# A change to a kernel

A Trainium2 kernel in Tile. Each change is traced through the code before it is run; then its result is given, and at the end why.

## The inputs

From the reference program:

~~~python
D_MODEL = 1024
BATCH = 1
SEQ = 2048
DEPTH = 1
D_MIX = D_MODEL
HEAD_DIM = 64
W_A = D_MIX // 4
W_B = D_MIX // 4
W_C = D_MIX - W_A - W_B
N_HEADS_A = W_A // HEAD_DIM
N_Q_HEADS = W_C // HEAD_DIM
GQA_GROUP = 4
N_KV_HEADS = N_Q_HEADS // GQA_GROUP
KV_W = N_KV_HEADS * HEAD_DIM
CHUNK = 128
CONV_WIDTH = 31
CONV_PAD = CONV_WIDTH // 2
WINDOW = 128
BLOCK = 128
N_BUCKETS = 32
MAX_DISTANCE = 128
LN_EPS = 1e-5
NEG_INF = -1e30
DEEPNORM_ALPHA = (2 * DEPTH) ** 0.25
DEEPNORM_BETA = (8 * DEPTH) ** -0.25
SPLITS = (W_A, W_A, W_A,
          W_B, W_B, W_B,
          W_C, KV_W, KV_W, W_C)
D_IN = 3 * W_A + 3 * W_B + 2 * W_C + 2 * KV_W
ATTN_WIDTH = 3 * D_MODEL // 4
N_ATTN_HEADS = ATTN_WIDTH // HEAD_DIM
CONV_WIDTH_2 = D_MODEL - ATTN_WIDTH
MIX_WIDTH = ATTN_WIDTH + CONV_WIDTH_2
IN_WIDTH = 4 * ATTN_WIDTH + 4 * CONV_WIDTH_2
CONV_K = 3
DILATED_PATTERNS = ((128, 1), (512, 4), (2048, 16))
ROPE_THETA = 10000.0
NORM_EPS = 1e-6
_drawn_inputs = setup_inputs
def setup_inputs(seed=0):
    out = dict(first_inputs(seed))
    for name, value in second_inputs(seed + 1).items():
        if name != "x":
            out[name + "_2"] = value
    return out
def setup_inputs(seed=0):
    import zlib
    import numpy as np
    out = dict(_drawn_inputs(seed))
    spreads = {}
    factors = {'gmlp_ln_g': 7.308,
     'gmlp_ln_b': 8.0,
     'b_spatial': 3.601,
     'conv_b': 8.0,
     'conv_ln_g': 6.17,
     'conv_ln_b': 8.0,
     'attn_sink': 64.0,
     'rel_bias': 3.238,
     'norm_pre_g_2': 3.735,
     'norm_post_g_2': 46.444}
    for name, (base, spread) in spreads.items():
        noise = np.random.default_rng([zlib.crc32(name.encode()), seed]).standard_normal(out[name].shape)
        drawn = base * np.exp(spread * noise) if base else spread * noise
        out[name] = __import__('jax').numpy.asarray(drawn.astype(out[name].dtype))
    for name, factor in factors.items():
        out[name] = (out[name] * factor).astype(out[name].dtype)
    return out
~~~

## The kernel

This version passes the check below.

~~~python
import itertools
import math
from contextlib import ExitStack
import numpy as np
import concourse.bass as bass
import concourse.tile as tile
from concourse import mybir
from concourse._compat import with_exitstack
from concourse.masks import make_identity
F = mybir.dt.float32
R = mybir.dt.float32r
AF = mybir.ActivationFunctionType
OP = mybir.AluOpType
AX = mybir.AxisListType
S = 2048
D = 1024
NEG = -1e30
ALPHA = 2.0 ** 0.25
GELU_C = math.sqrt(2.0 / math.pi)
@with_exitstack
def tile_hybrid(
    ctx: ExitStack,
    tc: tile.TileContext,
    x, ln_in_g, ln_in_b, w_in, gmlp_ln_g, gmlp_ln_b, w_spatial, b_spatial, conv_w, conv_b,
    conv_ln_g, conv_ln_b, attn_sink, rel_bias, w_out, post_ln_g, post_ln_b, norm_pre_g_2,
    w_in_2, conv_w_2, w_out_2, norm_post_g_2,
    c_cos, c_sin, c_hot, c_mask1, c_mask23, c_same,
    out,
):
    nc = tc.nc
    x = x[0]
    out = out[0]
    w_in = w_in[0]
    w_out = w_out[0]
    P = ctx.enter_context(tc.tile_pool(name="sb", bufs=1))
    dram = ctx.enter_context(tc.tile_pool(name="dram", bufs=1, space=bass.MemoryType.DRAM))
    psum = ctx.enter_context(tc.tile_pool(name="psum", bufs=1, space=bass.MemoryType.PSUM))
    BANKS = {"A": 3, "B": 2, "C": 2, "D": 1}
    def bank(tag):
        return psum.tile([128, 512], F, tag=tag, name="ps" + tag, bufs=BANKS[tag])
    def big(name, ty=F):
        return P.tile([128, 4096], ty, tag="big", name=name, bufs=10)
    def t2(name, ty=F):
        return P.tile([128, 512], ty, tag="t2", name=name, bufs=7)
    def wt(tag, ty, bufs):
        return P.tile([128, 8, 128], ty, tag=tag, name=tag, bufs=bufs)
    def small(name, shape, bufs=1):
        return P.tile(shape, F, tag=name, name=name, bufs=bufs)
    def dma(dst, src):
        nc.sync.dma_start(dst, src)
    def col(ap, n, name):
        t = small(name, [128, n])
        dma(t, ap.rearrange("(e p) -> p e", p=128))
        return t
    def row(dst, ap):
        n = dst.shape[-1]
        dma(dst, bass.AP(tensor=ap.tensor, offset=ap.offset, ap=[[0, dst.shape[0]], [1, n]]))
    def sub_lo(eng, dst, src, hi):
        eng.tensor_tensor(dst, src, hi.bitcast(F), op=OP.subtract)
    def copy(dst, src, **kw):
        nc.scalar.activation(dst, src, AF.Copy, **kw)
    def transpose4(pt, src):
        for t in range(4):
            nc.tensor.transpose(pt[:, t * 128:t * 128 + 128], src(t), ident)
    ident = small("ident", [128, 128])
    make_identity(nc, ident)
    mhalf = small("mhalf", [128, 4])
    nc.vector.memset(mhalf, -0.5)
    def rsqrt(dst, v, tmp):
        n = v.shape[1]
        nc.gpsimd.tensor_tensor(dst, v, mhalf[:, :n], op=OP.pow)
        nc.vector.tensor_tensor(tmp, dst, dst, op=OP.mult)
        nc.vector.scalar_tensor_tensor(tmp, tmp, -0.5, v, op0=OP.mult, op1=OP.mult)
        nc.vector.scalar_tensor_tensor(dst, tmp, 1.5, dst, op0=OP.add, op1=OP.mult)
    def dt(name, shape):
        return dram.tile(shape, F, name=name)
    d_qhi, d_qlo = dt("d_qhi", [512, S]), dt("d_qlo", [512, S])
    d_khi, d_klo = dt("d_khi", [128, S]), dt("d_klo", [128, S])
    d_v1 = dt("d_v1", [16, 128, 256])
    d_gu = dt("d_gu", [256, S])
    d_sp, d_yb, d_bg = dt("d_sp", [256, S]), dt("d_yb", [256, S]), dt("d_bg", [256, S])
    d_cg = dt("d_cg", [512, S])
    d_x1 = dt("d_x1", [S, D])
    d_q2hi, d_q2lo = dt("d_q2hi", [768, S]), dt("d_q2lo", [768, S])
    d_k2hi, d_k2lo = dt("d_k2hi", [768, S]), dt("d_k2lo", [768, S])
    d_v2, d_v2f = dt("d_v2", [S, 12, 128]), dt("d_v2f", [S, 12, 64])
    d_g2, d_cv2, d_o2 = dt("d_g2", [768, S]), dt("d_cv2", [256, S]), dt("d_o2", [768, S])
    d_bias = dt("d_bias", [128, 4096])
    rstd_s = small("rstd_s", [128, 16])
    nmr_s = small("nmr_s", [128, 16])
    def split_weights(ap):
        raw, hi, lo = wt("wraw", F, 1), wt("whi", R, 3), wt("wlo", R, 3)
        dma(raw, ap.rearrange("(k p) c -> p k c", p=128))
        copy(hi, raw)
        sub_lo(nc.gpsimd, lo, raw, hi)
        return hi, lo
    def group(w, cols, rhs, by_chunk=False):
        n = len(cols)
        if by_chunk:
            wps = [split_weights(w[:, c0:c0 + 128]) for c0 in cols]
        for i in range(4 * n):
            c, e = divmod(i, n) if by_chunk else (i % 4, i // 4)
            if not by_chunk and c == 0:
                wp = split_weights(w[:, cols[e]:cols[e] + 128])
            hi, lo = wps[e] if by_chunk else wp
            xh, xl = rhs[c]
            ps = bank("A")
            for k in range(8):
                nc.tensor.matmul(ps, hi[:, k], xh[:, k], start=k == 0, stop=False)
                nc.tensor.matmul(ps, hi[:, k], xl[:, k], start=False, stop=False)
                nc.tensor.matmul(ps, lo[:, k], xh[:, k], start=False, stop=k == 7)
            yield c, e, slice(c * 512, c * 512 + 512), ps
    def silu2(dst, ps):
        t = t2("t")
        nc.scalar.activation(t, ps, AF.Tanh, scale=0.5)
        nc.vector.scalar_tensor_tensor(dst if dst is not None else t, t, 1.0, ps, op0=OP.add, op1=OP.mult)
        return t
    def gelu2(dst, ps):
        u = t2("u")
        nc.scalar.activation(u, ps, AF.Square)
        nc.vector.tensor_scalar(u, u, 0.044715, 1.0, op0=OP.mult, op1=OP.add)
        nc.vector.tensor_tensor(u, u, ps, op=OP.mult)
        nc.scalar.activation(u, u, AF.Tanh, scale=GELU_C)
        nc.vector.scalar_tensor_tensor(dst, u, 1.0, ps, op0=OP.add, op1=OP.mult)
    def token_norm(tag, chunk, eps, btag):
        st, mv = small(tag + "st", [128, 4, 6], 2), small(tag + "mv", [128, 4, 2], 2)
        ve, tmp, rs = small(tag + "ve", [128, 4], 2), small(tag + "vt", [128, 4], 2), small(tag + "rs", [128, 4], 2)
        pts = []
        for hf in range(2):
            pt = bank(btag)
            for t in range(2):
                for e in range(2):
                    tt = hf * 2 + t
                    nc.tensor.transpose(pt[:, t * 256 + e * 128:t * 256 + e * 128 + 128], chunk[:, e, tt * 128:tt * 128 + 128], ident)
            for t in range(2):
                nc.vector.bn_stats(st[:, hf * 2 + t], pt[:, t * 256:t * 256 + 256])
                nc.vector.bn_aggr(mv[:, hf * 2 + t], st[:, hf * 2 + t])
            pts.append(pt)
        nc.vector.tensor_scalar(ve, mv[:, :, 1], eps, None, op0=OP.add)
        rsqrt(rs, ve, tmp)
        def normed(dst, t):
            nc.vector.tensor_scalar(dst, pts[t // 2][:, (t % 2) * 256:(t % 2) * 256 + 256], mv[:, t, 0:1], rs[:, t:t + 1], op0=OP.subtract, op1=OP.mult)
        return normed
    XT, XC = [], []
    def load_x(c):
        xc = big("xc").rearrange("p (t d) -> p t d", t=4)
        for t in range(4):
            dma(xc[:, t], x[c * 512 + t * 128:c * 512 + t * 128 + 128])
        XC.append(xc)
    load_x(0)
    g_in, b_in = col(ln_in_g, 8, "g_in"), col(ln_in_b, 8, "b_in")
    load_x(1)
    first = group(w_in, (1280, 1408, 2304), XT, True)
    def first_gates():
        for _ in range(3):
            c, e, cs, ps = next(first)
            t = silu2(None, ps)
            dma(d_bg[e * 128:e * 128 + 128, cs] if e < 2 else d_cg[0:128, cs], t)
    for c in range(4):
        xc = XC[c]
        st, mv = small("xst", [128, 4, 2, 6], 2), small("xmv", [128, 4, 2], 2)
        ve, tmp = small("xve", [128, 4], 2), small("xvt", [128, 4], 2)
        cs = slice(c * 4, c * 4 + 4)
        for t in range(4):
            for hf in range(2):
                nc.vector.bn_stats(st[:, t, hf], xc[:, t, hf * 512:hf * 512 + 512])
            nc.vector.bn_aggr(mv[:, t], st[:, t].rearrange("p a b -> p (a b)"))
        nc.vector.tensor_scalar(ve, mv[:, :, 1], 1e-5, None, op0=OP.add)
        rsqrt(rstd_s[:, cs], ve, tmp)
        nc.vector.scalar_tensor_tensor(nmr_s[:, cs], mv[:, :, 0], -1.0, rstd_s[:, cs], op0=OP.mult, op1=OP.mult)
        for t in range(4):
            i = c * 4 + t
            if t % 2:
                nc.vector.tensor_scalar(xc[:, t], xc[:, t], mv[:, t, 0:1], rstd_s[:, i:i + 1], op0=OP.subtract, op1=OP.mult)
            else:
                nc.scalar.activation(xc[:, t], xc[:, t], AF.Identity, bias=nmr_s[:, i:i + 1], scale=rstd_s[:, i:i + 1])
        xh, xl = (big(q, R).rearrange("p (k t) -> p k t", k=8) for q in ("xh", "xl"))
        for d in range(8):
            pt = bank("B")
            transpose4(pt, lambda t: xc[:, t, d * 128:d * 128 + 128])
            u = t2("u")
            nc.vector.tensor_scalar(u, pt, g_in[:, d:d + 1], b_in[:, d:d + 1], op0=OP.mult, op1=OP.add)
            nc.scalar.activation(xh[:, d], pt, AF.Identity, bias=b_in[:, d:d + 1], scale=g_in[:, d:d + 1])
            sub_lo(nc.gpsimd, xl[:, d], u, xh[:, d])
        XT.append((xh, xl))
        if c < 2:
            load_x(c + 2)
        if c:
            first_gates()
    first_gates()
    def glu(e, cs, ps):
        t = t2("t")
        nc.scalar.activation(t, ps, AF.Tanh, scale=0.5)
        nc.vector.scalar_tensor_tensor(y2[:, e, cs], t, 1.0, y2[:, e, cs], op0=OP.add, op1=OP.mult)
    y2 = big("y2").rearrange("p (e t) -> p e t", e=2)
    for c, e, cs, ps in group(w_in, (768, 1024, 896, 1152), XT):
        if e % 2 == 0:
            copy(y2[:, e // 2, cs], ps)
        else:
            glu(e // 2, cs, ps)
    sc = big("scr")
    acc = sc[:, 0:1024].rearrange("p (e t) -> p e t", e=2)
    yn = sc[:, 0:1024].rearrange("p (t c) -> p t c", t=4)
    gvs = [sc[:, 1024 + q * 1024:2048 + q * 1024] for q in range(2)]
    ws = sc[:, 3072:3584]
    bs = sc[:, 3584:3840].rearrange("p (a t) -> p a t", a=2)
    cw_raw = sc[0:31, 3840:4096]
    cwt = small("cwt", [128, 2, 31])
    dma(cw_raw, conv_w[0])
    pt = bank("C")
    for e in range(2):
        nc.tensor.transpose(pt[:, e * 32:e * 32 + 31], cw_raw[:, e * 128:e * 128 + 128], ident[:31, :31])
    nc.vector.tensor_scalar(cwt, pt[:, 0:64].rearrange("p (e k) -> p e k", e=2)[:, :, 0:31], 0.5, None, op0=OP.mult)
    cb, clg, clb = col(conv_b[0], 2, "cb"), col(conv_ln_g[0], 2, "clg"), col(conv_ln_b[0], 2, "clb")
    clg2, clb2 = small("clg2", [128, 2]), small("clb2", [128, 2])
    nc.vector.tensor_scalar(clg2, clg, 0.5, None, op0=OP.mult)
    nc.vector.tensor_scalar(clb2, clb, 0.5, None, op0=OP.mult)
    def conv_steps():
        for c in range(4):
            cs = slice(c * 512, c * 512 + 512)
            for e in range(2):
                nc.vector.tensor_scalar(acc[:, e], y2[:, e, cs], cwt[:, e, 15:16], cb[:, e:e + 1], op0=OP.mult, op1=OP.add)
                for k in range(31):
                    if k == 15:
                        continue
                    a = max(0, 15 - k - c * 512)
                    z = min(512, S + 15 - k - c * 512)
                    o = c * 512 + k - 15
                    if k % 3 == 0:
                        yield
                    nc.vector.scalar_tensor_tensor(acc[:, e, a:z], y2[:, e, o + a:o + z], cwt[:, e, k:k + 1], acc[:, e, a:z], op0=OP.mult, op1=OP.add)
            yield
            normed = token_norm("c", acc, 1e-5, "C")
            yield
            for t in range(4):
                normed(yn[:, t], t)
            for e in range(2):
                pt = bank("C")
                transpose4(pt, lambda t: yn[:, t, e * 128:e * 128 + 128])
                es = slice(e * 128, e * 128 + 128)
                cth, cu, bgt = t2("cth"), t2("cu"), t2("bgt")
                dma(bgt, d_bg[es, cs])
                nc.scalar.activation(cth, pt, AF.Tanh, bias=clb2[:, e:e + 1], scale=clg2[:, e:e + 1])
                nc.vector.tensor_scalar(cu, pt, clg[:, e:e + 1], clb[:, e:e + 1], op0=OP.mult, op1=OP.add)
                nc.vector.scalar_tensor_tensor(cu, cth, 1.0, cu, op0=OP.add, op1=OP.mult)
                nc.gpsimd.tensor_tensor(cu, cu, bgt, op=OP.mult)
                dma(d_yb[es, cs], cu)
                yield
    conv = conv_steps()
    def behind(units, each=1):
        for u in units:
            yield u
            for _ in range(each):
                next(conv, None)
    for q in range(2):
        for c, e, cs, ps in behind(group(w_in, (q * 128, 512 + q * 128), XT, True), 2):
            if e == 0:
                gu = t2("gu")
                gelu2(gu, ps)
            else:
                t = silu2(None, ps)
                nc.vector.tensor_tensor(gu, gu, t, op=OP.mult)
                dma(d_gu[q * 128:q * 128 + 128, cs], gu)
    glg, glb = col(gmlp_ln_g[0], 2, "glg"), col(gmlp_ln_b[0], 2, "glb")
    for h in range(4):
        row(bs[(h % 2) * 64:(h % 2) * 64 + 64, h // 2], b_spatial[0, h])
    wsr = t2("wsr").rearrange("p (h j) -> p h j", h=4)
    dma(wsr, w_spatial[0].rearrange("h i j -> i h j"))
    pt = bank("B")
    transpose4(pt, lambda h: wsr[:, h])
    copy(ws, pt)
    ones = t2("ones")[:, 0:64]
    nc.vector.memset(ones, 1.0)
    pt = bank("D")
    for h in range(4):
        nc.tensor.matmul(pt[(h % 2) * 64:(h % 2) * 64 + 64, h // 2 * 128:h // 2 * 128 + 128], ones, ws[:, h * 128:h * 128 + 128], start=True, stop=True)
    for q in range(2):
        nc.vector.scalar_tensor_tensor(bs[:, q], pt[:, q * 128:q * 128 + 128], glb[:, q:q + 1], bs[:, q], op0=OP.mult, op1=OP.add)
    def put_q(rows, cs, ps):
        hi, lo = t2("qh", R), t2("ql", R)
        copy(hi, ps, scale=0.125)
        nc.vector.scalar_tensor_tensor(lo, ps, 0.125, hi.bitcast(F), op0=OP.mult, op1=OP.subtract)
        dma(d_qhi[rows, cs], hi.bitcast(F))
        dma(d_qlo[rows, cs], lo.bitcast(F))
    for c, e, cs, ps in behind(group(w_in, (256, 384, 1536), XT, True)):
        gv = gvs[c % 2].rearrange("p (e t) -> p e t", e=2)
        if e == 2:
            put_q(slice(0, 128), cs, ps)
            continue
        gelu2(gv[:, e], ps)
        if e == 0:
            continue
        normed = token_norm("g", gv, 4e-5, "B")
        vn = gvs[c % 2].rearrange("p (t c) -> p t c", t=4)
        for t in range(4):
            normed(vn[:, t], t)
        for q in range(2):
            ps2 = bank("D")
            for t in range(4):
                for h in (2 * q, 2 * q + 1):
                    o = ps2[(h % 2) * 64:(h % 2) * 64 + 64, t * 128:t * 128 + 128]
                    nc.tensor.matmul(o, vn[:, t, h * 64:h * 64 + 64], ws[:, h * 128:h * 128 + 128], start=True, stop=True)
            gu, sv = t2("gu"), t2("sv")
            dma(gu, d_gu[q * 128:q * 128 + 128, cs])
            nc.vector.scalar_tensor_tensor(
                sv.rearrange("p (t i) -> p t i", t=4), ps2.rearrange("p (t i) -> p t i", t=4), glg[:, q:q + 1],
                bs[:, q].unsqueeze(1).to_broadcast([128, 4, 128]), op0=OP.mult, op1=OP.add)
            nc.gpsimd.tensor_tensor(sv, sv, gu, op=OP.mult)
            dma(d_sp[q * 128:q * 128 + 128, cs], sv)
    for c, e, cs, ps in behind(group(w_in, (1664, 1792, 1920), XT), 2):
        put_q(slice(128 + e * 128, 256 + e * 128), cs, ps)
    for c, e, cs, ps in behind(group(w_in, (2048, 2176), XT), 2):
        if e == 0:
            hi, lo = t2("kh", R), t2("kl", R)
            copy(hi, ps)
            sub_lo(nc.vector, lo, ps, hi)
            dma(d_khi[:, cs], hi.bitcast(F))
            dma(d_klo[:, cs], lo.bitcast(F))
        else:
            vf = t2("vf")
            copy(vf, ps)
            pt = bank("B")
            transpose4(pt, lambda t: vf[:, t * 128:t * 128 + 128])
            for q in range(2):
                vt = t2("vt1", R)
                src = pt[:, q * 256:q * 256 + 256].rearrange("p (v d) -> p v d", v=4)
                v4 = vt.rearrange("p (v d) -> p v d", v=4)
                copy(v4[:, :, 64:128], src)
                sub_lo(nc.vector, v4[:, :, 0:64], src, v4[:, :, 64:128])
                dst = d_v1[4 * c + 2 * q:4 * c + 2 * q + 2].rearrange("t p d -> p t d")
                dma(dst, vt.rearrange("p (t d) -> p t d", t=2).bitcast(F))
    relx = small("relx", [33, 8])
    nc.vector.memset(relx, NEG)
    dma(relx[0:32], rel_bias)
    hot = t2("hot")[0:33]
    dma(hot, c_hot)
    for h in range(8):
        rb, bv = t2("rb")[0:33, 0:128], t2("bv")
        nc.vector.tensor_copy(rb, relx[:, h:h + 1].to_broadcast([33, 128]))
        pb = bank("D")
        nc.tensor.matmul(pb, rb, hot, start=True, stop=True)
        nc.vector.tensor_copy(bv, pb)
        dma(d_bias[:, h * 512:h * 512 + 512], bv)
    def last_gates(n):
        for _ in range(n):
            c, e, cs, ps = next(last)
            t = silu2(None, ps)
            dma(d_cg[128 + e * 128:256 + e * 128, cs], t)
    last = behind(group(w_in, (2432, 2560, 2688), XT, True), 2)
    last_gates(6)
    for _ in conv:
        pass
    wo = [], []
    def split_wout(dst, raw, w, hf):
        raw = raw.rearrange("p (k c) -> p k c", k=8)
        hi, lo = (big(q, R).rearrange("p (k c) -> p k c", k=8) for q in ("woh", "wol"))
        src = w[:, hf * 512:hf * 512 + 512].rearrange("(k p) c -> p k c", p=128)
        for j in range(4):
            js = slice(2 * j, 2 * j + 2)
            dma(raw[:, js], src[:, js])
            copy(hi[:, js], raw[:, js])
            sub_lo(nc.vector if j % 2 else nc.gpsimd, lo[:, js], raw[:, js], hi[:, js])
        dst[0].append(hi)
        dst[1].append(lo)
    def out_proj(hf, mh, ml, wo, tag):
        ps = bank(tag)
        hi, lo = wo[0][hf], wo[1][hf]
        for k in range(8):
            nc.tensor.matmul(ps, mh[:, k], hi[:, k], start=k == 0, stop=False)
            nc.tensor.matmul(ps, mh[:, k], lo[:, k], start=False, stop=False)
            nc.tensor.matmul(ps, ml[:, k], hi[:, k], start=False, stop=k == 7)
        return ps
    T = [big("arena%d" % i) for i in range(6)]
    bias = T[0][:, 0:3072].rearrange("p (h k) -> p h k", h=8)
    ag, ab, pg, pb = T[0][:, 3072:4096], T[1][:, 3072:4096], T[5][:, 2048:3072], T[5][:, 3072:4096]
    XR = [T[5][:, 0:1024], T[5][:, 1024:2048], T[2][:, 3072:4096]]
    dma(bias, bass.AP(tensor=d_bias.tensor, offset=d_bias.offset + 127, ap=[[4095, 128], [512, 8], [1, 384]]))
    sink = small("sink", [128, 8])
    row(sink, attn_sink[0])
    def band(b):
        k0, k1 = max(b - 1, 0), min(b + 1, 15)
        return k0, k1 - k0 + 1
    def attn_load(b):
        k0, nk = band(b)
        n = nk * 128
        bsl, kw = slice(b * 128, b * 128 + 128), slice(k0 * 128, k0 * 128 + n)
        A = T[3 + b % 2]
        Y = A[:, 0:1024].rearrange("p (h t) -> p h t", h=8)
        XX = A[:, 1024:1792].rearrange("p (v t) -> p v t", v=2)
        KL = A[:, 1792:2176]
        for kv in range(2):
            hr, lr = slice(kv * 64, kv * 64 + 64), slice((1 - kv) * 64, (1 - kv) * 64 + 64)
            qs = slice(kv * 256, kv * 256 + 256)
            dma(Y[hr, 4 * kv:4 * kv + 4], d_qhi[qs, bsl].rearrange("(h d) t -> d h t", d=64))
            dma(Y[lr, 4 * kv:4 * kv + 4], d_qlo[qs, bsl].rearrange("(h d) t -> d h t", d=64))
            dma(XX[kv * 64:kv * 64 + 64, :, :n], d_khi[:, kw].rearrange("(v d) t -> d v t", d=64))
        dma(KL[:, :n], d_klo[:, kw])
        return Y.bitcast(R), XX.bitcast(R), KL.bitcast(R)
    def val_load(b):
        k0, nk = band(b)
        bsl = slice(b * 128, b * 128 + 128)
        A = T[3 + b % 2]
        V = A[:, 2176:2944].rearrange("p (t d) -> p t d", t=3)
        cg, sy = A[:, 2944:3456], A[:, 3456:3968].rearrange("p (e t) -> p e t", e=4)
        dma(V[:, :nk], d_v1[k0:k0 + nk].rearrange("t p d -> p t d"))
        dma(cg.rearrange("p (e t) -> p e t", e=4), d_cg[:, bsl].rearrange("(e p) t -> p e t", p=128))
        dma(sy[:, 0:2], d_sp[:, bsl].rearrange("(e p) t -> p e t", p=128))
        dma(sy[:, 2:4], d_yb[:, bsl].rearrange("(e p) t -> p e t", p=128))
        return V.bitcast(R), cg, sy
    def scores1(b, loaded):
        k0, nk = band(b)
        n, ko = nk * 128, (k0 - (b - 1)) * 128
        Y, XX, KL = loaded
        s = T[1 + b % 2][:, 0:3072].rearrange("p (h k) -> p h k", h=8)
        m, dn, es = small("m", [128, 8], 2), small("dn", [128, 8], 2), small("es", [128, 8], 2)
        for h in range(8):
            kv = h // 4
            hr = slice(kv * 64, kv * 64 + 64)
            ps = bank("A")
            nc.tensor.matmul(ps[:, :n], Y[:, h], XX[:, kv, :n], start=True, stop=False)
            nc.tensor.matmul(ps[:, :n], Y[hr, h], KL[hr, :n], start=False, stop=True)
            nc.vector.tensor_tensor_reduce(
                out=s[:, h, :n], in0=ps[:, :n], in1=bias[:, h, ko:ko + n], scale=1.0, scalar=-3e38,
                op0=OP.add, op1=OP.max, accum_out=m[:, h:h + 1])
        for q in range(2):
            g = slice(4 * q, 4 * q + 4)
            nc.vector.tensor_tensor(m[:, g], m[:, g], sink[:, g], op=OP.max)
            nc.vector.tensor_tensor(es[:, g], sink[:, g], m[:, g], op=OP.subtract)
            nc.vector.tensor_scalar(m[:, g], m[:, g], -1.0, None, op0=OP.mult)
            for h in range(4 * q, 4 * q + 4):
                nc.scalar.activation(s[:, h, :n], s[:, h, :n], AF.Exp, bias=m[:, h:h + 1], accum_out=dn[:, h:h + 1])
            nc.scalar.activation(es[:, g], es[:, g], AF.Exp)
            nc.vector.tensor_tensor(dn[:, g], dn[:, g], es[:, g], op=OP.add)
            nc.vector.reciprocal(dn[:, g], dn[:, g])
            for h in range(4 * q, 4 * q + 4):
                nc.gpsimd.tensor_scalar(s[:, h, :n], s[:, h, :n], dn[:, h:h + 1], 1.0, op0=OP.mult, op1=OP.mult)
        return s
    def values1(b, s, loaded):
        k0, nk = band(b)
        V, cg, sy = loaded
        mh, ml = wt("whi", R, 3), wt("wlo", R, 3)
        mix = t2("mix")
        for kv in range(2):
            po = bank("D")
            for kt in range(nk):
                pt = bank("B")
                transpose4(pt, lambda g: s[:, 4 * kv + g, kt * 128:kt * 128 + 128])
                th, tl = t2("pTh", R), t2("pTl", R)
                copy(th, pt)
                sub_lo(nc.vector, tl, pt, th)
                vv = V[:, kt, kv * 128:kv * 128 + 128]
                nc.tensor.matmul(po, vv, th, start=kt == 0, stop=False)
                nc.tensor.matmul(po, vv, tl, start=False, stop=kt == nk - 1)
            ot = t2("ot")[0:64].rearrange("p (a b t) -> p a b t", a=2, b=2)
            p4 = po.rearrange("p (a b t) -> p a b t", a=2, b=2)
            copy(ot, p4[64:128])
            for pr in range(2):
                nc.vector.tensor_tensor(mix[pr * 64:pr * 64 + 64, kv * 256:kv * 256 + 256].rearrange("p (a t) -> p a t", a=2), p4[0:64, :, pr], ot[:, :, pr], op=OP.add)
        nc.vector.tensor_tensor(mix, mix, cg, op=OP.mult)
        for q, sc_, src in ((0, 0.25, sy), (1, 0.5, mix.rearrange("p (e t) -> p e t", e=4))):
            qs = slice(4 * q, 4 * q + 4)
            copy(mh[:, qs], src, scale=sc_)
            nc.vector.scalar_tensor_tensor(ml[:, qs], src, sc_, mh[:, qs].bitcast(F), op0=OP.mult, op1=OP.subtract)
        return mh, ml
    def output1(b, mixed):
        bsl = slice(b * 128, b * 128 + 128)
        xr = XR[b % 3]
        st, mv, sm = small("ost", [128, 2, 6], 2), small("omv", [128, 2], 2), small("osm", [128, 4], 2)
        for hf in range(2):
            ps = out_proj(hf, *mixed, wo, "C")
            hs = slice(hf * 512, hf * 512 + 512)
            nc.vector.tensor_tensor(xr[:, hs], xr[:, hs], ps, op=OP.add)
            nc.vector.bn_stats(st[:, hf], xr[:, hs])
        nc.vector.bn_aggr(mv, st.rearrange("p a b -> p (a b)"))
        nc.vector.tensor_scalar(sm[:, 0:1], mv[:, 1:2], 1e-5, None, op0=OP.add)
        rsqrt(sm[:, 1:2], sm[:, 0:1], sm[:, 2:3])
        nc.vector.tensor_scalar(xr, xr, mv[:, 0:1], sm[:, 1:2], op0=OP.subtract, op1=OP.mult)
        nc.gpsimd.tensor_tensor(xr, xr, pg, op=OP.mult)
        nc.gpsimd.tensor_tensor(xr, xr, pb, op=OP.add)
        dma(d_x1[bsl], xr)
    def residual(b):
        xr = XR[b % 3]
        dma(xr, x[b * 128:b * 128 + 128])
        nc.scalar.activation(xr, xr, AF.Identity, bias=nmr_s[:, b:b + 1], scale=rstd_s[:, b:b + 1])
        nc.gpsimd.tensor_tensor(xr, xr, ag, op=OP.mult)
        nc.gpsimd.tensor_tensor(xr, xr, ab, op=OP.add)
    qk = attn_load(0)
    s_next = scores1(0, qk)
    vv_next = val_load(0)
    qk = attn_load(1)
    last_gates(2)
    split_wout(wo, T[2], w_out, 0)
    last_gates(4)
    split_wout(wo, T[5], w_out, 1)
    row(ag, ln_in_g)
    row(ab, ln_in_b)
    row(pg, post_ln_g[0])
    row(pb, post_ln_b[0])
    nc.vector.tensor_scalar(ag, ag, ALPHA, None, op0=OP.mult)
    nc.vector.tensor_scalar(ab, ab, ALPHA, None, op0=OP.mult)
    def r4(t):
        return t.rearrange("p (r i) -> p r i", r=4)
    def at(t, rs, w):
        return t[rs].rearrange("p (r i) -> p r i", r=4)[:, :, 128 * w:128 * w + 128]
    g2 = col(norm_pre_g_2, 8, "g2")
    HT = []
    def norm2(w):
        xc = big("xc2").rearrange("p (r d) -> p r d", r=4)
        src = d_x1[w * 512:w * 512 + 512].rearrange("(p r) d -> p r d", r=4)
        for r in range(4):
            dma(xc[:, r], src[:, r])
        hh, hl = (big(q, R).rearrange("p (k t) -> p k t", k=8) for q in ("hh", "hl"))
        ms, mq = small("ms", [128, 4], 2), small("mq", [128, 4, 2], 2)
        rs, tmp = small("hrs", [128, 4], 2), small("hvt", [128, 4], 2)
        for t in range(4):
            for q in range(2):
                nc.scalar.activation(hh[:, 2 * t + q], xc[:, t, q * 512:q * 512 + 512], AF.Square, accum_out=mq[:, t, q:q + 1])
        nc.vector.tensor_tensor(ms, mq[:, :, 0], mq[:, :, 1], op=OP.add)
        nc.vector.tensor_scalar(ms, ms, 1.0 / D, 1e-6, op0=OP.mult, op1=OP.add)
        rsqrt(rs, ms, tmp)
        for t in range(4):
            nc.vector.tensor_scalar(xc[:, t], xc[:, t], rs[:, t:t + 1], None, op0=OP.mult)
        for d in range(8):
            pt = bank("B")
            transpose4(pt, lambda t: xc[:, t, d * 128:d * 128 + 128])
            copy(hh[:, d], pt, scale=g2[:, d:d + 1])
            nc.vector.scalar_tensor_tensor(hl[:, d], pt, g2[:, d:d + 1], hh[:, d].bitcast(F), op0=OP.mult, op1=OP.subtract)
        HT.append((hh, hl))
    def gates2(cols):
        for w, e, _, ps in group(w_in_2, cols, HT, True):
            t = silu2(None, ps)
            r0 = cols[e] - 2304
            dma(at(d_g2, slice(r0, r0 + 128), w), r4(t))
            yield
    def ahead(gen, n):
        for _ in range(n):
            next(gen)
    mixed = None
    for b in range(17):
        s_now, vals = s_next, vv_next
        if b < 15:
            s_next = scores1(b + 1, qk)
            vv_next = val_load(b + 1)
            if b < 14:
                qk = attn_load(b + 2)
        if b < 16:
            residual(b)
        if b:
            output1(b - 1, mixed)
        if b < 16:
            mixed = values1(b, s_now, vals)
        if b == 15:
            norm2(0)
    gates = gates2((2304, 2432, 2560))
    norm2(1)
    ahead(gates, 3)
    norm2(2)
    ahead(gates, 3)
    norm2(3)
    ahead(gates, 6)
    cs_t = big("cs").rearrange("p (q t) -> p q t", q=2)
    dma(cs_t[:, 0], c_cos)
    dma(cs_t[:, 1], c_sin)
    rw2 = big("rope").rearrange("p (n t) -> p n t", n=8)
    step = 0
    for j in range(3):
        for c0, sc_, dhi, dlo in ((0, 0.125, d_q2hi, d_q2lo), (768, 1.0, d_k2hi, d_k2lo)):
            for w, e, ws, ps in group(w_in_2, (c0 + j * 256, c0 + j * 256 + 128), HT):
                sw, tt = rw2[:, step % 4], rw2[:, 4 + step % 4]
                step += 1
                hi, lo = t2("rhi", R), t2("rlo", R)
                for q in range(4):
                    copy(sw[(q ^ 1) * 32:(q ^ 1) * 32 + 32], ps[q * 32:q * 32 + 32])
                nc.vector.tensor_tensor(tt, ps, cs_t[:, 0, ws], op=OP.mult)
                nc.gpsimd.tensor_tensor(sw, sw, cs_t[:, 1, ws], op=OP.mult)
                nc.vector.tensor_tensor(tt, tt, sw, op=OP.add)
                copy(hi, tt, scale=sc_)
                nc.vector.scalar_tensor_tensor(lo, tt, sc_, hi.bitcast(F), op0=OP.mult, op1=OP.subtract)
                rsl = slice(j * 256 + e * 128, j * 256 + e * 128 + 128)
                dma(at(dhi, rsl, w), r4(hi).bitcast(F))
                dma(at(dlo, rsl, w), r4(lo).bitcast(F))
        for w, e, ws, ps in group(w_in_2, (1536 + j * 256, 1664 + j * 256), HT):
            vf = t2("vf")
            copy(vf, ps)
            pt = bank("B")
            transpose4(pt, lambda r: vf[:, r * 128:r * 128 + 128])
            vt = t2("vt2f")
            copy(vt, pt)
            dma(d_v2f[w * 512:w * 512 + 512, 4 * j + 2 * e:4 * j + 2 * e + 2].rearrange("(p r) h d -> p r h d", r=4), vt.rearrange("p (r h d) -> p r h d", r=4, h=2))
            for q in range(2):
                vt = t2("vt2", R)
                src = pt[:, q * 256:q * 256 + 256].rearrange("p (v d) -> p v d", v=4)
                v4 = vt.rearrange("p (v d) -> p v d", v=4)
                copy(v4[:, :, 64:128], src)
                sub_lo(nc.vector, v4[:, :, 0:64], src, v4[:, :, 64:128])
                dst = d_v2[w * 512:w * 512 + 512, 4 * j + 2 * e:4 * j + 2 * e + 2].rearrange("(p r) h d -> p r h d", r=4)[:, 2 * q:2 * q + 2]
                dma(dst, vt.rearrange("p (r h d) -> p r h d", r=2, h=2).bitcast(F))
    cw2, cw2r = small("cw2", [128, 2, 3]), t2("cw2r")[0:3, 0:256]
    dma(cw2r, conv_w_2)
    pt = bank("B")
    for e in range(2):
        nc.tensor.transpose(pt[:, e * 4:e * 4 + 3], cw2r[:, e * 128:e * 128 + 128], ident[:3, :3])
    nc.vector.tensor_copy(cw2, pt[:, 0:8].rearrange("p (e k) -> p e k", e=2)[:, :, 0:3])
    for j in range(2):
        u = big("u2").rearrange("p (k t) -> p k t", k=8)
        o = 3072 + j * 128
        for w, e, _, ps in group(w_in_2, (o, o + 512), HT):
            us = u[:, 2:6, 128 * w:128 * w + 128]
            if e == 0:
                copy(us, r4(ps))
            else:
                nc.vector.tensor_tensor(us, us, r4(ps), op=OP.mult)
        nc.vector.memset(u[:, 0:2, 0:1], 0.0)
        nc.vector.tensor_copy(u[:, 0:2, 1:512], u[:, 4:6, 0:511])
        for k in range(4):
            nc.vector.tensor_scalar(u[:, k], u[:, k], cw2[:, j, 0:1], None, op0=OP.mult)
            for i in (1, 2):
                nc.vector.scalar_tensor_tensor(u[:, k], u[:, k + i], cw2[:, j, i:i + 1], u[:, k], op0=OP.mult, op1=OP.add)
        for w, e, _, ps in group(w_in_2, (o + 256, o + 768), HT):
            ys = u[:, 0:4, 128 * w:128 * w + 128]
            if e == 0:
                nc.vector.tensor_tensor(ys, ys, r4(ps), op=OP.mult)
            else:
                t = silu2(None, ps)
                nc.vector.tensor_tensor(ys, ys, r4(t), op=OP.mult)
        dma(d_cv2[j * 128:j * 128 + 128], u[:, 0:4].rearrange("p r i -> p (r i)"))
    for _ in gates2((2688, 2816, 2944)):
        pass
    cst = wt("wraw", F, 1).rearrange("p a b -> p (a b)")
    mask1, same, dm, mask23 = cst[:, 0:256], cst[:, 256:384], cst[:, 384:388], cst[:, 512:1024]
    dma(mask1, c_mask1)
    dma(mask23, c_mask23)
    dma(cst[:, 256:388], c_same)
    YN, ZZ, VV = big("YN", R), big("ZZ", R), big("VV", R)
    VB = VV[:, 0:2048].rearrange("p (n d) -> p n d", n=16)
    split1 = VV[:, 2048:3072], VV[:, 3072:4096]
    VC = {}
    PA, PB = big("PA"), big("PB")
    P1 = [PA[:, 0:2048], PA[:, 2048:4096], PB[:, 0:2048]]
    gp2, rp2 = PB[:, 2048:3072], PB[:, 3072:4096]
    PC = [big("PC%d" % i) for i in range(3)]
    sums_t = wt("whi", F, 3).rearrange("p a b -> p (a b)")
    heads = {}
    def load_qk(h):
        hs = slice(h * 64, h * 64 + 64)
        odd = h % 2
        hr, lr = slice(odd * 64, odd * 64 + 64), slice(64 - odd * 64, 128 - odd * 64)
        YX = big("YX", R)
        Yp, Xp = YX[:, 0:2048], YX[:, 2048:4096]
        Yn, Zp = YN[:, odd * 2048:odd * 2048 + 2048], ZZ[:, (h // 2 % 2) * 2048:(h // 2 % 2) * 2048 + 2048]
        dma(Yp[hr].bitcast(F), d_q2hi[hs])
        dma(Yp[lr].bitcast(F), d_q2lo[hs])
        if not odd:
            dma(Zp.bitcast(F), d_k2lo[h * 64:h * 64 + 128])
        dma(Xp[0:64].bitcast(F), d_k2hi[hs])
        dma(Xp[64:128].bitcast(F), d_k2hi[hs])
        nc.vector.tensor_copy(Yn.rearrange("p (b r i) -> p b r i", r=4, i=32), Yp.bitcast(F).rearrange("p (r b i) -> p b r i", r=4, i=32))
        heads[h] = (Yp, Xp, Yn, Zp[hr], hr)
    def load_vc(h):
        VC[h] = wt("wlo", F, 3).rearrange("p a (b d) -> p (a b) d", b=2)
        for r in range(4):
            dma(VC[h][:, r * 4:r * 4 + 4], d_v2f[:, h].rearrange("(w p r) d -> r p w d", r=4, p=128)[r])
    def load_vb(h):
        for r in range(4):
            dma(VB[r * 32:r * 32 + 32].bitcast(F), d_v2[:, h].rearrange("(b i r) d -> r i b d", r=4, i=32)[r])
    tags = itertools.cycle('BBD')
    def exchange(dst, src):
        Z, C = small("Z", [128, 4, 2, 4], 2), small("C", [128, 4, 2, 4], 2)
        nc.vector.tensor_tensor(Z, src.unsqueeze(1).to_broadcast([128, 4, 2, 4]), dm.unsqueeze(2).unsqueeze(3).to_broadcast([128, 4, 2, 4]), op=OP.mult)
        pe = bank("D")[:, 0:32]
        nc.tensor.matmul(pe, same, Z.rearrange("p r w b -> p (r w b)"), start=True, stop=True)
        nc.vector.tensor_tensor(C, pe.rearrange("p (r w b) -> p r w b", r=4, w=2), dm.unsqueeze(1).unsqueeze(2).to_broadcast([128, 4, 2, 4]), op=OP.mult)
        nc.vector.tensor_reduce(dst, C, op=OP.add, axis=AX.X)
    class Unit:
        def __init__(self, u):
            self.u = u
            self.h, self.half = divmod(u, 2)
            self.w0 = 2 * self.half
            self.p1 = P1[u % 3].rearrange("p (b k) -> p b k", b=8)
            self.po = {}
        def pc(self, r, w):
            n0 = 128 * self.w0 + 128
            n, o = (n0, r * n0) if w == self.w0 else (n0 + 128, 4 * n0 + r * (n0 + 128))
            return PC[self.u % 3][:, o:o + n]
        def own1(self, i):
            return 0 if 8 * self.half + i else 128
        def score1(self, i):
            if i == 0:
                self.X1, self.X2 = small("X1", [128, 2, 8], 3), small("X2", [128, 2, 8], 3)
            Yp, Xp, Yn, Zp, hr = heads[self.h]
            X4, Z4 = (t.rearrange("p (r b i) -> p b r i", r=4, i=32) for t in (Xp, Zp))
            b = 8 * self.half + i
            ps = bank("A")
            t0 = 0 if b else 1
            n = (2 - t0) * 128
            bsl = slice(b * 128, b * 128 + 128)
            ks = slice(b - 1 + t0, b + 1)
            nc.tensor.matmul(ps[:, :n], Yn[:, bsl], X4[:, ks], start=True, stop=False)
            nc.tensor.matmul(ps[:, :n], Yn[hr, bsl], Z4[:, ks], start=False, stop=True)
            nc.vector.tensor_tensor_reduce(
                out=self.p1[:, i, t0 * 128:256], in0=ps[:, :n], in1=mask1[:, t0 * 128:256], scale=1.0, scalar=-3e38,
                op0=OP.add, op1=OP.max, accum_out=self.X1[:, 0, i:i + 1])
        def score2(self, i):
            Yp, Xp, Yn, Zp, hr = heads[self.h]
            w, r = self.w0 + i // 4, i % 4
            ps = bank("A")
            n = 128 * w + 128
            qs = slice(r * 512 + w * 128, r * 512 + w * 128 + 128)
            nc.tensor.matmul(ps[:, :n], Yp[:, qs], Xp[:, r * 512:r * 512 + n], start=True, stop=False)
            nc.tensor.matmul(ps[:, :n], Yp[hr, qs], Zp[:, r * 512:r * 512 + n], start=False, stop=True)
            k = r * 2 + i // 4
            nc.vector.tensor_tensor_reduce(
                out=self.pc(r, w), in0=ps[:, :n], in1=mask23[:, 512 - n:512], scale=1.0, scalar=-3e38,
                op0=OP.add, op1=OP.max, accum_out=self.X2[:, 0, k:k + 1])
        def maxima(self):
            M, nm = small("M", [128, 8], 2), small("nm", [128, 2, 8], 3)
            self.nm = nm
            exchange(M.rearrange("p (r w) -> p r w", r=4), self.X1[:, 0].rearrange("p (w b) -> p w b", b=4))
            nc.vector.tensor_tensor(M, M, self.X2[:, 0], op=OP.max)
            nc.vector.tensor_scalar(nm[:, 1], M, -1.0, None, op0=OP.mult)
            exchange(nm[:, 0].rearrange("p (w b) -> p b w", b=4), nm[:, 1].rearrange("p (r w) -> p w r", r=4))
        def exp1(self, i):
            v = self.p1[:, i, self.own1(i):256]
            nc.scalar.activation(v, v, AF.Exp, bias=self.nm[:, 0, i:i + 1], accum_out=self.X1[:, 1, i:i + 1])
        def exp2(self, i):
            w, r = self.w0 + i // 4, i % 4
            k = r * 2 + i // 4
            v = self.pc(r, w)
            nc.scalar.activation(v, v, AF.Exp, bias=self.nm[:, 1, k:k + 1], accum_out=self.X2[:, 1, k:k + 1])
        def put1(self, w):
            wl = 4 * (w - self.w0)
            po = self.po[w] = bank("C")
            th, tl = split1 if w % 2 == 0 else (wt(q, R, 3).rearrange("p a b -> p (a b)") for q in ("whi", "wlo"))
            for j, blk in enumerate((((0, 1), (1, 0), (2, 1), (3, 0)), ((1, 1), (2, 0), (3, 1), (0, 0)))):
                if w == 0 and j:
                    blk = blk[:3]
                pt = bank(next(tags))
                for i, (b, own) in enumerate(blk):
                    nc.tensor.transpose(pt[:, i * 128:i * 128 + 128], self.p1[:, wl + b, own * 128:own * 128 + 128], ident)
                n = len(blk) * 128
                js = slice(j * 512, j * 512 + n)
                copy(th[:, js], pt[:, :n])
                sub_lo(nc.vector, tl[:, js], pt[:, :n], th[:, js])
                yield
            p4 = po.rearrange("p (r b i) -> p r b i", r=4, b=4)
            def products(kb, src, b0, nb):
                for T_ in (th, tl):
                    rhs = T_[:, src:src + nb * 128].rearrange("p (b r i) -> p r b i", b=nb, r=4)
                    nc.tensor.matmul(p4[:, :, b0:b0 + nb], VB[:, 4 * w + kb], rhs, start=kb == 0 and T_ is th, stop=False)
            products(0, 0, 0, 2)
            products(2, 256, 2, 2)
            products(1, 512, 1, 2)
            if w:
                products(-1, 896, 0, 1)
            products(3, 768, 3, 1)
            yield
        def put2(self, w):
            po = self.po[w]
            blocks = [(r, kb) for r in range(4) for kb in range(w + 1)]
            for j in range(w + 1):
                pt = bank(next(tags))
                for i, (r, kb) in enumerate(blocks[4 * j:4 * j + 4]):
                    nc.tensor.transpose(pt[:, i * 128:i * 128 + 128], self.pc(r, w)[:, kb * 128:kb * 128 + 128], ident)
                th = t2("pT")
                copy(th, pt)
                for i, (r, kb) in enumerate(blocks[4 * j:4 * j + 4]):
                    nc.tensor.matmul(po[0:64, r * 128:r * 128 + 128], VC[self.h][:, r * 4 + kb], th[:, i * 128:i * 128 + 128], start=False, stop=j == w and i == 3)
                if j == w:
                    nc.tensor.matmul(po[64:128, 0:2], ident[0:1, 64:128], ident[0:1, 0:2], start=False, stop=True)
                yield
            ot = sums_t[0:64, (w % 2) * 512:(w % 2) * 512 + 512]
            copy(ot, po[64:128])
            nc.vector.tensor_tensor(ot, po[0:64], ot, op=OP.add)
            dma(at(d_o2, slice(self.h * 64, self.h * 64 + 64), w), r4(ot))
            yield
        def sums(self):
            h, half, w0 = self.h, self.half, self.w0
            if h % 2 == 0:
                den[half] = small("den%d" % half, [128, 2, 8], 2)
            dn = den[half][:, h % 2]
            exchange(dn.rearrange("p (r w) -> p r w", r=4), self.X1[:, 1].rearrange("p (w b) -> p w b", b=4))
            nc.vector.tensor_tensor(dn, dn, self.X2[:, 1], op=OP.add)
            if h % 2 == 0:
                return
            nc.vector.reciprocal(den[half], den[half])
            pt = bank("D")
            nc.tensor.transpose(pt[0:16, 0:128], den[half].rearrange("p h k -> p (h k)"), ident)
            rt = small("rt", [16, 128])
            copy(rt, pt[0:16, 0:128])
            d_rd = dt("d_rd%d" % self.u, [16, 128])
            dma(d_rd, rt)
            for q in range(2):
                dma(rp2[q * 64:q * 64 + 64], bass.AP(tensor=d_rd.tensor, offset=d_rd.offset + q * 1024, ap=[[0, 64], [1, 1024]]))
            es = slice((h - 1) * 64, h * 64 + 64)
            gsl = d_g2[es].rearrange("p (r i) -> p r i", r=4)[:, :, w0 * 128:w0 * 128 + 256]
            g4 = gp2.rearrange("p (r i) -> p r i", r=4)
            dma(g4, gsl)
            nc.gpsimd.tensor_tensor(gp2, gp2, rp2, op=OP.mult)
            dma(gsl, g4)
    den = {}
    events = []
    def at_time(t, f, *a):
        events.append((t, len(events), f, a))
    LAG, DEL = 0.4, 0.2
    for u in range(24):
        U = Unit(u)
        n0 = 128 * U.w0 + 128
        cols = [1024, 1024, 4 * n0, 4 * (n0 + 128)]
        tot = float(sum(cols))
        ends = np.cumsum([0] + cols) / tot
        for q in range(4):
            a, d = ends[q], (ends[q + 1] - ends[q])
            for i in range(4):
                k = (q % 2) * 4 + i
                at_time(u - 1 + a + d * i / 4, U.score1 if q < 2 else U.score2, k)
                at_time(u + DEL + a + d * i / 4, U.exp1 if q < 2 else U.exp2, k)
            w = U.w0 + q % 2
            gen = U.put1(w) if q < 2 else U.put2(w)
            n = 3 if q < 2 else w + 2
            for i in range(n):
                at_time(u + DEL + a + d + LAG + d * i / n * 0.999, next, gen, None)
        at_time(u + DEL - 0.0001, U.maxima)
        at_time(u + DEL + 1.1, U.sums)
    for h in range(12):
        at_time(2 * h - 2.5 if h else -2, load_qk, h)
        at_time(2 * h - 0.44 + LAG + DEL if h else -0.2, load_vb, h)
        at_time(2 * h + LAG + DEL + 0.365 if h else -0.4, load_vc, h)
    wo2 = [], []
    fin = {}
    def load_wout2(hf):
        split_wout(wo2, big("wor"), w_out_2, hf)
    def load_gain():
        fin["g"] = wt("wraw", F, 1).rearrange("p a b -> p (a b)")
        row(fin["g"], norm_post_g_2)
    def load_out2(w):
        xr = big("xr2").rearrange("p (r d) -> p r d", r=4)
        mx = big("mx").rearrange("p (e r t) -> p e r t", e=8, r=4)
        gt = big("gt")[:, 0:3072].rearrange("p (e r t) -> p e r t", e=6, r=4)
        for e in range(2):
            dma(mx[:, 6 + e], at(d_cv2, slice(e * 128, e * 128 + 128), w))
        for e in range(5):
            es = slice(e * 128, e * 128 + 128)
            dma(mx[:, e], at(d_o2, es, w))
            dma(gt[:, e], at(d_g2, es, w))
        es = slice(640, 768)
        dma(mx[:, 5], at(d_o2, es, w))
        dma(gt[:, 5], at(d_g2, es, w))
        for r in range(4):
            dma(xr[:, r], d_x1[w * 512:w * 512 + 512].rearrange("(p r) d -> p r d", r=4)[:, r])
        fin[w] = xr, mx, gt
    def out2(w, r):
        xr, mx, gt = fin[w]
        gp = fin["g"]
        nc.gpsimd.tensor_tensor(mx[:, 0:6, r], mx[:, 0:6, r], gt[:, :, r], op=OP.mult)
        mh, ml = wt("whi", R, 3), wt("wlo", R, 3)
        copy(mh, mx[:, :, r], scale=0.5)
        nc.vector.scalar_tensor_tensor(ml, mx[:, :, r], 0.5, mh.bitcast(F), op0=OP.mult, op1=OP.subtract)
        sm, sv = small("fsm", [128, 2], 2), small("fsv", [128, 4], 2)
        pss = []
        for hf in range(2):
            ps = out_proj(hf, mh, ml, wo2, "AC"[hf])
            nc.scalar.activation(t2("junk"), ps, AF.Square, accum_out=sm[:, hf:hf + 1])
            pss.append(ps)
        nc.vector.tensor_tensor(sv[:, 0:1], sm[:, 0:1], sm[:, 1:2], op=OP.add)
        nc.vector.tensor_scalar(sv[:, 0:1], sv[:, 0:1], 1.0 / D, 1e-6, op0=OP.mult, op1=OP.add)
        rsqrt(sv[:, 1:2], sv[:, 0:1], sv[:, 2:3])
        for hf in range(2):
            hsl = slice(hf * 512, hf * 512 + 512)
            yo = t2("yo")
            nc.vector.scalar_tensor_tensor(yo, pss[hf], sv[:, 1:2], gp[:, hsl], op0=OP.mult, op1=OP.mult)
            nc.gpsimd.tensor_tensor(xr[:, r, hsl], xr[:, r, hsl], yo, op=OP.add)
        dma(out[w * 512:w * 512 + 512].rearrange("(p r) d -> p r d", r=4)[:, r], xr[:, r])
    at_time(22.2, load_wout2, 0)
    at_time(23.05, load_wout2, 1)
    at_time(23.4, load_gain)
    at_time(23.41, load_out2, 0)
    at_time(23.9, load_out2, 1)
    for w in range(4):
        if w > 1:
            at_time(25 + w - 1.4, load_out2, w)
        for r in range(4):
            at_time(25 + w + 0.25 * r, out2, w, r)
    for t, _, f, a in sorted(events, key=lambda e: e[:2]):
        f(*a)
def _consts():
    f = np.float32
    w, r, p = np.meshgrid(np.arange(4), np.arange(4), np.arange(128), indexing="ij")
    t = (512 * w + 4 * p + r).reshape(-1)
    inv = (f(10000.0) ** (-np.arange(32, dtype=f) * f(2.0) / f(64))).astype(f)
    ang = (t.astype(f)[None, :] * inv[:, None]).astype(f).astype(np.float64)
    cos, sin = np.cos(ang).astype(f), np.sin(ang).astype(f)
    cos = np.concatenate([cos] * 4, 0)
    sin = np.concatenate([-sin, sin, -sin, sin], 0)
    rel = np.arange(512) - 255
    n = np.abs(rel)
    large = 8 + np.array([sum(a * a >= 64 * 2 ** k for k in range(1, 64)) for a in n])
    bucket = np.where(rel > 0, 16, 0) + np.where(n < 8, n, np.minimum(large, 15))
    hot = np.zeros((33, 512), f)
    hot[bucket, np.arange(512)] = 1.0
    hot[:, n > 128] = 0.0
    hot[32, n > 128] = 1.0
    tq = np.arange(128)[:, None]
    o, r, i = np.meshgrid(np.arange(2), np.arange(4), np.arange(32), indexing="ij")
    dist = 4 * (tq % 32) + tq // 32 - (128 * (o - 1) + 4 * i + r).reshape(1, -1)
    mask1 = np.where((dist >= 0) & (dist <= 128), 0.0, NEG).astype(f)
    dist = tq - (np.arange(512)[None, :] - 384)
    mult = ((dist >= 0) & (dist <= 128)).astype(int) + ((dist >= 0) & (dist % 4 == 0))
    mask23 = np.where(mult == 0, NEG, np.where(mult == 2, math.log(2.0), 0.0)).astype(f)
    q = np.arange(128)[:, None]
    same = q % 32 == np.arange(128)[None, :] % 32
    d = np.arange(4)[None, :] == q // 32
    same = np.concatenate([same, d], 1).astype(f)
    return {"c_cos": cos, "c_sin": sin, "c_hot": hot, "c_mask1": mask1, "c_mask23": mask23, "c_same": same}
_INS = ['x', 'ln_in_g', 'ln_in_b', 'w_in', 'gmlp_ln_g', 'gmlp_ln_b', 'w_spatial', 'b_spatial', 'conv_w', 'conv_b',
        'conv_ln_g', 'conv_ln_b', 'attn_sink', 'rel_bias', 'w_out', 'post_ln_g', 'post_ln_b', 'norm_pre_g_2',
        'w_in_2', 'conv_w_2', 'w_out_2', 'norm_post_g_2']
_CONSTS = ['c_cos', 'c_sin', 'c_hot', 'c_mask1', 'c_mask23', 'c_same']
_OUTS = [((1, 2048, 1024), 'float32')]
def _build(inputs):
    import concourse.bacc as _bacc
    import concourse.tile as _tile
    nc = _bacc.Bacc("TRN2", target_bir_lowering=False, num_devices=1)
    arrays, args = {}, []
    given = dict(inputs)
    given.update(_consts())
    for name in _INS + _CONSTS:
        a = np.ascontiguousarray(given[name])
        arrays[f"in_{name}_dram"] = a
        args.append(nc.dram_tensor(f"in_{name}_dram", a.shape, mybir.dt.from_np(a.dtype), kind="ExternalInput").ap())
    for i, (shape, dtype) in enumerate(_OUTS):
        args.append(nc.dram_tensor(f"out_{i}_dram", shape, mybir.dt.from_np(np.dtype(dtype)), kind="ExternalOutput").ap())
    with _tile.TileContext(nc) as tc:
        tile_hybrid(tc, *args)
    return nc, arrays
def kernel(**inputs):
    from concourse.bass_utils import run_bass_kernel_spmd as _run
    nc, arrays = _build(inputs)
    r = _run(nc, [arrays], core_ids=[0])
    return r.results[0]["out_0_dram"]
~~~

## The check

Each version is built for the chip and then run in the instruction-level simulator with its race detector on. The run must end, and the outputs must be finite and agree with the reference within bounds. A version can fail by a data race, a semaphore race, a deadlock, NaN or inf, wrong values, a read of memory that it has not written, or a refusal by the build. The simulator fills memory that was never written with NaN and refuses most reads of bytes that still belong to an earlier tile. Tile gives a tile its slot at its first write; tiles of one tag take their slots in the order in which the code first writes them, while other ready work may be reordered; a deadlock over slots is found when the kernel is built.

## Change 1, to the kernel above

~~~diff
--- before.py
+++ after.py
@@ -801,7 +801,7 @@
     events = []
     def at_time(t, f, *a):
         events.append((t, len(events), f, a))
-    LAG, DEL = 0.4, 0.2
+    LAG, DEL = -0.2, 0.5
     for u in range(24):
         U = Unit(u)
         n0 = 128 * U.w0 + 128
@@ -873,13 +873,14 @@
     at_time(22.2, load_wout2, 0)
     at_time(23.05, load_wout2, 1)
     at_time(23.4, load_gain)
-    at_time(23.41, load_out2, 0)
-    at_time(23.9, load_out2, 1)
+    late = LAG + DEL
+    at_time(23.21 + late, load_out2, 0)
+    at_time(23.7 + late, load_out2, 1)
     for w in range(4):
         if w > 1:
-            at_time(25 + w - 1.4, load_out2, w)
+            at_time(24.8 + late + w - 1.4, load_out2, w)
         for r in range(4):
-            at_time(25 + w + 0.25 * r, out2, w, r)
+            at_time(24.8 + late + w + 0.25 * r, out2, w, r)
     for t, _, f, a in sorted(events, key=lambda e: e[:2]):
         f(*a)
 def _consts():
~~~

### Trace

1. The diff, hunk by hunk.
 - `LAG, DEL = -0.2, 0.5` replaces `0.4, 0.2`. It moves every `exp1`/`exp2`, `put1`/`put2`, `maxima`, `sums`, `load_vb` and `load_vc` event. Touched: P1/PC regions, VV, tag `wlo`, PSUM tags B/C/D, `d_o2`, `d_g2`.
 - `late = LAG + DEL` equals 0.3 (was 0.6). `load_out2` for w=0,1 moves to 23.51 and 24.0; later loads and `out2` move by +0.1. Touched: `big`, `whi`, `wlo`.

2. Event times. The list is sorted by time and the functions run in that order, so time sets program order. For half 0, `cols` = 1024, 1024, 512, 1024; the total is 3584 and `ends` = 0, .2857, .5714, .7143, 1. For half 1, `cols` = 1024, 1024, 1536, 2048 and `ends` = 0, .1818, .3636, .6364, 1.

3. Are the maxima ready? Unit u's scores run from u-1 to about u-.07. `maxima` is at u+.4999 and the first `exp1` at u+.5. X1, X2 and nm are written before use. Closed.

4. Does `put1` still follow `exp1`? Unit 0, q=0: `exp1` is at .500, .571, .643, .714 for blocks 0 to 3. `put1(0)` steps at .5+.2857-.2 = .586, then .681 and .776. Its first step transposes `((0, 1), (1, 0), (2, 1), (3, 0))`, which includes blocks 2 and 3. At .586 only blocks 0 and 1 have been exponentiated, so blocks 2 and 3 are read as raw scores. Dependencies follow program order, so the in-place Exp is held behind the read (a WAR edge) and nothing races.

5. Same question for `put2`. Unit 0, q=2: its first step is at .5+.7143-.2 = 1.014, while `exp2` for w=0 starts at 1.071. All four blocks are read raw. Middle trip, u=11 (half 1), q=3: `put2` starts at 12.300; `exp2` for that w runs 12.136, 12.227, 12.318, 12.409, so r=2,3 are still raw then. Its j=0 step takes `blocks[0:4]`, all r=0, but j=2 and j=3 come at 12.445 and later, after the Exps. Short groups are thus hit harder than long ones.

6. What is in a raw score? `score1` adds `mask1`, which holds NEG = -1e30 above the diagonal, and `score2` adds `mask23` likewise. Block (2, own 1) is a diagonal block, so raw -1e30 entries reach the transpose, `th`, and the product with VB. The product is finite, of order 1e30 times V. `d_o2` then holds values near 1e30.

7. Do these stay finite downstream? `out2` multiplies by the gate and reciprocal, scales by 0.5 and projects: values remain far above 1e19 in ordinary rows. Then `nc.scalar.activation(t2("junk"), ps, AF.Square, accum_out=...)` squares them; the Trainium skill gives ScalarE FP32 compute, so about 1e55 becomes inf. In `rsqrt`, inf to the power -0.5 is 0, and `tmp * -0.5 * v` is 0 times inf, which is NaN. That reaches `out`.

8. Does `load_out2(0)` see final gates? Unit 22's `sums` is at 22+.5+1.1 = 23.6 and rewrites `d_g2` rows 640 to 767 for w=0,1. `load_out2(0)` at 23.51 reads `gt[:, 5]` before that: the gate lacks its reciprocal. A second, finite error. `load_out2(1)` at 24.0 follows 23.6; unit 23's `sums` at 24.6 precedes the load of w=2 at 25.7.

9. VB and VC. `load_vb(h)` at 2h-.14 follows unit 2h-1's last `put1` step, about 2h-.215, and precedes the next use at 2h+.776. `load_vc(h)` at 2h+.665 follows the last `put2` step near 2h+.59 and precedes 2h+1.014. Closed.

10. Slots. Tag C has 2 banks: unit 0's `po[0]` ends at 1.16 and `po[1]` at 1.49; the third is first written about 1.60. `big`: `load_out2(2)` at 25.7 precedes `out2(0, 3)` at 25.85, whose operands already have slots, so it can drain. `load_gain` waits on `cst`, last read by `sums` at 24.6, which needs nothing from it. No cycle appears.

11. Weighing. The raw scores in step 4 are certain on every schedule, and their -1e30 masks overflow in Square. The stale gate of step 8 is also certain but only finite. No race, slot cycle or refusal appears, so the forecast is non-finite output.

Verdict before the run: it produces NaN or inf (chance of passing: 2 in 100).

### Result

The version produced NaN or inf.

~~~text
NonfiniteError: dt.float32@psA_18541_set:[[512, 128], [1, 512]]_acted has 65536 nonfinite elements, 100%
~~~

## Trying a fix

Steps 4 to 7 found it: negative `LAG`. In `out2`, `Square` reads bank `psA`, the message's 128 by 512 tile; all 65536 nonfinite elements are likely its squared values. Step 8's stale gate comes from `DEL` 0.5. Puts must follow Exps, and `sums` must precede `load_out2(0)`.

~~~diff
--- before.py
+++ after.py
@@ -802,5 +802,5 @@
     def at_time(t, f, *a):
         events.append((t, len(events), f, a))
-    LAG, DEL = -0.2, 0.5
+    LAG, DEL = 0.1, 0.2
     for u in range(24):
         U = Unit(u)
~~~

The sum stays 0.3, so every put, load and `out2` keeps its changed time. Each put starts at least 0.1 after its group's Exps end. Unit 22's `sums` moves to 23.3, before `load_out2(0)` at 23.51; unit 23's, at 24.3, precedes 25.7. Unit 22 stores `d_o2` for w=0 by 23.09. The 10 `big` slots and the single D bank remain a small risk, since Exps and puts interleave anew. Chance of passing: 91 in 100.

The patched version passed the check.

The pass, in the simulator alone and not on a chip, shows the patch cures the fault, with both values of the line changed together. The stale gate is misattributed in "comes from `DEL` 0.5": `DEL` cancels between `sums` (22+`DEL`+1.1) and `load_out2(0)` (23.21+`LAG`+`DEL`), so `LAG` must exceed -0.11. The sum 0.3 and a shorter `LAG` stay; the larger `DEL` is given up.

## Why change 1 failed

`exp1`/`exp2` rewrite scores in place, and `put1`/`put2` transpose them. Only event time orders the two, because `sorted(events, ...)` fixes program order and Tile keeps dependencies in that order. By the code, d/4+`LAG` must be positive for each `put1` and for `put2(0)`, whose first steps read all four blocks of the group; the shortest d, .1429 for `put2(0)`, sets `LAG` above -0.036. A `put2` of a later w has more slack, since its first step reads only the first rows r. `LAG` = 0.4 met this before. The gate's rule is `LAG` above -0.11. A chip would compute the same wrong program (not run).

The trace in hindsight. The forecast was right and the cause is the real one. Step 4 decided it, with steps 6 and 7 carrying the masks to Square. The message stops at the activation, so the later NaN through `rsqrt` is not shown by the run, and step 7's magnitude was an estimate.

Step 10 is false in "`po[0]` ends at 1.16": `put2(0)` has two steps, at 1.014 and 1.014+.1429·.999/2 = 1.086, and the last read is at 1.086. The conclusion about tag C stands. Step 1's "every" is too wide: for h=0 the `if h else` branches leave `load_vb` at -0.2 and `load_vc` at -0.4, so step 9's formulas hold for h of 1 and more; both h=0 loads still precede their first uses.

Step 8's stale gate is real in the failing code (23.51 before 23.6).

To carry over. When a change shifts software-pipeline offsets in a sorted event list, compare, per stage length, the event time of each consumer step with that of the last in-place producer whose data this step reads; Tile keeps dependencies in the order written and so cannot flag a consumer placed too early.
